# A change to a kernel

A Trainium2 kernel in Tile for eight cores. Each change is traced through the code before it is run; then its result is given, and at the end why.

## The inputs

From the reference program:

~~~python
D_MODEL = 1024
BATCH = 1
SEQ = 2048
DEPTH = 1
CHUNK = 64
Q_BLOCK = 128
DIFF_HEADS = 4
DIFF_HEAD_DIM = 64
DIFF_V_DIM = 2 * DIFF_HEAD_DIM
DIFF_WIDTH = DIFF_HEADS * DIFF_V_DIM
RET_HEADS = 4
RET_KEY_DIM = 64
RET_V_DIM = 128
RET_WIDTH = RET_HEADS * RET_V_DIM
MIX_WIDTH = DIFF_WIDTH + RET_WIDTH
D_FF = 2816
CONV_WIDTH = 3
EPS = 1e-6
IN_SPLIT = (DIFF_HEADS * 2 * DIFF_HEAD_DIM, DIFF_HEADS * 2 * DIFF_HEAD_DIM, DIFF_WIDTH,
            RET_HEADS * RET_KEY_DIM, RET_HEADS * RET_KEY_DIM, RET_WIDTH, RET_WIDTH)
IN_WIDTH = sum(IN_SPLIT)
kernel_name = "hymba_style_diffattn_retention_convffn"
_first_inputs = setup_float32
_narrow_inputs = setup_float32
~~~

The reference program's inputs, by name, type and shape, before any split over the cores:

~~~text
x: bfloat16 [1, 2048, 1024]
norm_mix_g: bfloat16 [1, 1024]
w_in: bfloat16 [1, 1024, 3072]
lambda_q1: bfloat16 [1, 64]
lambda_k1: bfloat16 [1, 64]
lambda_q2: bfloat16 [1, 64]
lambda_k2: bfloat16 [1, 64]
diff_subln_g: bfloat16 [1, 128]
ret_gn_g: bfloat16 [1, 512]
w_out: bfloat16 [1, 1024, 1024]
norm_ffn_g: bfloat16 [1, 1024]
w_up: bfloat16 [1, 1024, 5632]
conv_w: bfloat16 [1, 3, 2816]
conv_b: bfloat16 [1, 2816]
w_down: bfloat16 [1, 2816, 1024]
final_norm_g: bfloat16 [1024]
~~~

## The kernel

This version passes the check below. Parts that the changes do not touch are left out, as marked.

~~~python
import numpy as np
import concourse.bass as bass
import concourse.tile as tile
from concourse import mybir
from concourse.libnrt import PhysicalAddress, get_dma_mask_from_physical, logical_to_physical_core_id
from concourse.masks import make_identity
BF = mybir.dt.bfloat16
F32 = mybir.dt.float32
F16 = mybir.dt.float16
ACT = mybir.ActivationFunctionType
ALU = mybir.AluOpType
AX = mybir.AxisListType
GROUPS = [list(range(8))]
EPS = 1e-6
D = 1024
NF = 22
def input_shard_spec():
    return {}
def _tables():
    lg = np.log1p(-np.exp2(-5.0 - np.arange(4)))
    n = np.arange(128)
    same = (n[:, None] // 64) <= (n[None, :] // 64)
    intra = np.stack([np.exp(lg[h] * np.abs(n[:, None] - n[None, :])) * same for h in range(4)], 1)
    head = lambda hp: 2 * hp + (n // 64)
    rqdec = np.stack([np.exp(lg[head(hp)][:, None] * (n[None, :] + 1.0)) for hp in range(2)], 1)
    rkdec = np.exp(lg[None, :] * (127.0 - n[:, None]))
    g128 = np.stack([np.exp(lg[head(hp)] * 128.0) for hp in range(2)], 1)
    ret = np.concatenate([intra.reshape(128, -1), rqdec.reshape(128, -1), rkdec, g128], 1)
    dist = np.zeros((8, 128, 2, 8, 128), np.float64)
    i = n[:, None]
    j = n[None, :]
    for c in range(8):
        for tab, qb in enumerate((c, 8 + c)):
            for r in range(8):
                qp = 128 * qb + i
                kp = 128 * r + j
                ok = (kp // 64) <= (qp // 64)
                dist[c, :, tab, r, :] = np.where(ok, -np.abs(qp - kp), -1.0e30)
    lin = dist[:, :, 1].reshape(1024, 1024).astype(np.float16)
    msk = dist[:, :, 0].reshape(1024, 1024).astype(np.float32)
    return ret.astype(np.float32), lin, msk
def kernel(tc, ins, outs):
    nc = tc.nc
    out = outs[0]
    ret_np, lin_np, msk_np = _tables()
    ret_d = nc.inline_tensor(ret_np, name="ret_tab")
    lin_d = nc.inline_tensor(lin_np, name="lin_tab")
    msk_d = nc.inline_tensor(msk_np, name="msk_tab")
    x_d = ins["x"][0]
    win_d = ins["w_in"][0].rearrange("(k p) n -> p k n", p=128)
    wout_d = ins["w_out"][0].rearrange("(k p) n -> p k n", p=128)
    wup_d = ins["w_up"][0].rearrange("(k p) n -> p k n", p=128)
    wdn_d = ins["w_down"][0].rearrange("(k p) n -> p k n", p=128)
    from contextlib import ExitStack
    with ExitStack() as es:
        cp = es.enter_context(tc.tile_pool(name="const", bufs=1))
        sp = es.enter_context(tc.tile_pool(name="small", bufs=3))
        ar = es.enter_context(tc.tile_pool(name="arena", bufs=1))
        pa = es.enter_context(tc.tile_pool(name="psum", bufs=1, space=bass.MemoryType.PSUM))
        KB = 1024
        SLOT = [32 * KB + 8 * KB * i for i in range(10)]
        R1 = 112 * KB
        AT = R1 + 35 * KB
        G_OFF = [0, 16 * KB]
        def at_(shape, dt, name, off):
            return ar.tile(shape, dt, name=name, tag=name, offset=off)
        def bank(name, b, shape, dt=F32):
            return pa.tile(shape, dt, name=f"{name}{b}", tag=f"{name}{b}", offset=b * 2048)
        ops = []
        class Op:
            pass
        def op(eng, dur, prio, deps, fn, acq=(), rel=(), lat=0.1):
            x = Op()
            x.eng = (eng,) if isinstance(eng, str) else eng
            x.dur = dur if isinstance(dur, dict) else {e: dur for e in x.eng}
            x.prio, x.deps, x.fn, x.acq, x.rel, x.lat = prio, [d for d in deps if d is not None], fn, acq, rel, lat
            x.n = len(ops)
            x.done = None
            ops.append(x)
            return x
        xr = [cp.tile([128, D], BF, name=f"xr{t}") for t in range(2)]
        for arm in tc.SwitchCoreId([mybir.EngineType.SP], n=128):
            me = arm.logical % 8
            for t in range(2):
                nc.sync.dma_start(out=xr[t][:], in_=x_d[1024 * t + 128 * me:1024 * t + 128 * me + 128, :])
        spid = nc.sync.partition_id()
        vpid = nc.vector.partition_id()
        def dep(a, b, cls):
            tc.add_manual_dep(a.ins, b.ins.name, mybir.DependencyInfo(cls, mybir.DependencyReason.DATA), reason="issue order")
        def after(a, b):
            dep(a, b, mybir.DependencyClass.Sync)
        hist = []
        trig = [None]
        def big(dst, src):
            d = nc.sync.dma_start(out=dst, in_=src)
            if len(hist) >= 2:
                after(d, hist[-2])
            hist.append(d)
            if trig[0] is not None:
                after(d, trig[0])
                trig[0] = None
            return d
        W = {}
        def wload(nm, src, off):
            W[nm] = at_(list(src.shape), BF, "w_" + nm, off)
            return big(W[nm][:], src)
        vg = cp.tile([16, 128], BF, name="vg")
        nc.scalar.dma_start(out=vg[0:8, :], in_=ins["norm_mix_g"][0].rearrange("(k p) -> k p", p=128))
        nc.scalar.dma_start(out=vg[8:16, :], in_=ins["norm_ffn_g"][0].rearrange("(k p) -> k p", p=128))
        mhalf = cp.tile([128, 8], F32, name="mhalf")
        nc.gpsimd.memset(mhalf[:], -0.5)
        warm = cp.tile([128, 8], F32, name="warm")
        nc.scalar.activation(warm[:], mhalf[:], ACT.Exp)
        ident = cp.tile([128, 128], BF, name="ident")
        make_identity(nc, ident[:])
        vec = cp.tile([128, 128], BF, name="vec")
        OFF = {"dq": 0, "dk": 512, "dv": 1024, "rqk": 1536, "rv": 2048, "rg": 2560}
        wsrc = lambda nm: win_d[:, :, OFF[nm]:OFF[nm] + 512]
        for i, nm in enumerate(("dk", "dv", "dq")):
            wload(nm, wsrc(nm), SLOT[i])
        msk = cp.tile([128, 1024], F32, name="msk")
        lin = cp.tile([128, 1024], F16, name="lin")
        big(msk[:], msk_d[bass.ds(spid * 128, 128), :])
        dist = {(0, 0): msk[:], (1, 0): lin[:], (1, 1): msk[:]}
        rett = at_([128, 774], F32, "rett", R1)
        rgn = at_([128, 512], BF, "rgn", R1 + 3104)
        lamt = cp.tile([128, 4, 64], BF, name="lamt")
        gN = cp.tile([128, 16], F32, name="gN")
        pt = bank("tr", 6, [128, 1024], BF)
        nc.tensor.transpose(pt[:, 0:16], vg[:], ident[0:16, 0:16])
        nc.vector.tensor_copy(gN[:], pt[:, 0:16])
        lastpe = []
        def inorder(i):
            if lastpe is not None:
                if lastpe:
                    dep(i, lastpe[-1], mybir.DependencyClass.NoSync)
                lastpe.append(i)
        def busy_pe(n):
            z = bank("z", 4, [128, 512])
            for i in range(n):
                inorder(nc.tensor.matmul(z[:, 0:128], lhsT=ident[:], rhs=ident[:], start=True, stop=True))
        busy_pe(21)
        prev = []
        def rsqrt(src, n, eps, tag):
            v = sp.tile([128, 8], F32, name="v", tag="rv" + tag)
            first = nc.gpsimd.tensor_scalar(v[:, 0:n], src, eps, None, ALU.add)
            if prev and tag == "a":
                dep(first, prev[-1], mybir.DependencyClass.NoSync)
            r = sp.tile([128, 8], F32, name="r", tag="rr" + tag)
            prev.append(nc.gpsimd.tensor_tensor(r[:, 0:n], v[:, 0:n], mhalf[:, 0:n], ALU.pow))
            return r
        def transpose8(src, n=8, b=6):
            tr = bank("tr", b, [128, 1024], BF)
            for k in range(n):
                inorder(nc.tensor.transpose(tr[:, k * 128:(k + 1) * 128], src(k), ident[:]))
            return tr
        def gained(dst, tr, g_cols):
            nc.vector.tensor_tensor(dst, tr[:].rearrange("p (k q) -> p k q", k=8),
                                    g_cols.unsqueeze(2).broadcast_to([128, 8, 128]), ALU.mult)
        qT = cp.tile([128, 4, 256], BF, name="qT")
        gate = cp.tile([128, 2, 512], BF, name="gate")
        oT = [cp.tile([128, 8, 128], BF, name=f"oT{t}") for t in range(2)]
        G = [at_([128, 8, 1024], BF, f"G{t}", G_OFF[t]) for t in range(2)]
        o = R1 + 3104 + 1024
        def r1(shape, dt, name, nbytes, off=None):
            nonlocal o
            if off is None:
                off = o
                o += nbytes
            return at_(shape, dt, name, off)
        intra = rett[:, 0:512]
        rqdec = rett[:, 512:768].rearrange("p (h q) -> p h q", h=2)
        rkdec = rett[:, 768:772]
        g128 = rett[:, 772:774]
        hT = r1([128, 8, 256], BF, "hT", 4096)
        hoff = o
        hrow = [r1([128, D], BF, f"hrow{t}", 2048) for t in range(2)]
        koff = o
        kvm = [r1([128, 1024], BF, f"kvm{t}", 2048) for t in range(2)]
        rk = r1([128, 2, 256], BF, "rk", 1024)
        rks = r1([128, 2, 256], BF, "rks", 1024)
        rkT = r1([128, 2, 256], BF, "rkT", 1024)
        rv = r1([128, 2, 512], BF, "rv", 2048)
        stm = r1([128, 8, 64], BF, "stm", 1024)
        rcv = r1([128, 8, 64], BF, "rcv", 1024)
        cin = r1([128, 512], F32, "cin", 2048)
        dtab = r1([128, 512], F32, "dtab", 2048)
        sc = r1([128, 512], F32, "sc", 2048)
        sd = r1([128, 8, 64], BF, "sd", 1024)
        ssel = r1([128, 8, 64], BF, "ssel", 1024)
        th = r1([128, 512], BF, "th", 1024)
        hg = r1([128, 512], BF, "hg", 1024)
        assert o <= AT, o - R1
        for t in range(2):
            ss = sp.tile([128, 1], F32, name="ss", tag="ssa")
            if t == 0:
                nc.scalar.activation(hrow[t][:], xr[t][:], ACT.Square, scale=1.0 / 32, accum_out=ss[:])
            else:
                nc.vector.tensor_tensor_reduce(hrow[t][:], xr[t][:], xr[t][:], 1.0 / D, 0.0, ALU.mult, ALU.add, accum_out=ss[:])
            r = rsqrt(ss[:], 1, EPS, "a")
            sm = nc.vector.tensor_scalar_mul(hrow[t][:], xr[t][:], r[:, 0:1])
            tr2 = transpose8(lambda k: hrow[t][:, (k + 5) * 128:(k + 6) * 128], 3, b=2 + t)
            tr = transpose8(lambda k: hrow[t][:, k * 128:(k + 1) * 128], 5, b=6 + t)
            for k in range(5, 8):
                nc.scalar.mul(hT[:, k, t * 128:(t + 1) * 128], tr2[:, (k - 5) * 128:(k - 4) * 128], gN[:, k:k + 1])
            nc.vector.tensor_tensor(hT[:, 0:5, t * 128:(t + 1) * 128], tr[:, 0:640].rearrange("p (k q) -> p k q", k=5),
                                    gN[:, 0:5].unsqueeze(2).broadcast_to([128, 5, 128]), ALU.mult)
        busy_pe(3)
        lastpe = None
        def late(d):
            after(d, sm)
        rqp = r1([128, 4, 256], BF, "rqp", 0, hoff)
        rqd = r1([128, 4, 256], BF, "rqd", 0, hoff + 2048)
        late(nc.gpsimd.memset(vec[:], 0.0))
        for i, k in enumerate(("lambda_q1", "lambda_k1", "lambda_q2", "lambda_k2")):
            late(nc.gpsimd.dma_start(out=lamt[:, i, :], in_=ins[k][0].partition_broadcast(128)))
        late(nc.gpsimd.dma_start(out=hg[:], in_=ins["ret_gn_g"][0].partition_broadcast(128)))
        nc.gpsimd.tensor_scalar_mul(rgn[:], hg[:], 0.5)
        late(nc.sync.dma_start(out=vec[16:82, :], in_=ins["conv_w"][0].rearrange("w (k p) -> (w k) p", p=128)))
        late(nc.sync.dma_start(out=vec[82:104, :], in_=ins["conv_b"][0].rearrange("(k p) -> k p", p=128)))
        late(nc.sync.dma_start(out=vec[104:105, :], in_=ins["diff_subln_g"][:, :]))
        for z in (cin, dtab, rqp):
            late(nc.gpsimd.memset(z[:], 0.0))
        cin3 = cin[:].rearrange("p (h e b) -> p h e b", h=2, e=16)
        sc3 = sc[:].rearrange("p (h e b) -> p h e b", h=2, e=16)
        PEu = 0.24
        T0 = 14.0
        have = {nm: op("DMA", 0.0, -1, [], lambda: None) for nm in ("hT0", "hT1", "dk", "dv", "dq", "msk")}
        for nm, tm in (("hT0", 14.5), ("hT1", 15.5), ("dk", 15.0), ("dv", 18.2), ("dq", 21.5), ("msk", 23.5)):
            have[nm].done = tm
        V = {}
        def loader(nm, src, off, dur, prio, deps):
            have[nm] = op("DMA", dur, prio, deps, lambda: wload(nm, src, off), lat=2.0)
        def mmt(b):
            return bank("mm", b, [128, 512])
        def rows_mm(p, w, t, c0=0, n=512):
            for k in range(8):
                nc.tensor.matmul(p[:, 0:n], lhsT=hT[:, k, t * 128:(t + 1) * 128], rhs=w[:, k, c0:c0 + n],
                                 start=(k == 0), stop=(k == 7))
        def proj(key, nm, prio, t, deps=(), c0=0, n=512):
            def fn(b):
                V[key] = mmt(b["mm"])
                rows_mm(V[key], W[nm], t, c0, n)
            return op("PE", 8 * PEu * n / 512, prio, [have[nm], have[f"hT{t}"], *deps], fn, acq=("mm",))
        kvop = [None, None]
        kvpe = [None, None]
        kvc_ = [None, None]
        for t in range(2):
            def fdk(b, t=t):
                V["dk", t] = p = mmt(b["mm"])
                for h in range(4):
                    for k in range(8):
                        nc.tensor.matmul(p[:, h * 128:(h + 1) * 128], lhsT=W["dk"][:, k, h * 128:(h + 1) * 128],
                                         rhs=hT[:, k, t * 128:(t + 1) * 128], start=(k == 0), stop=(k == 7))
            e1 = op("PE", 2.0, t, [have["dk"], have[f"hT{t}"]], fdk, acq=("mm",))
            c1 = op("ACT", 0.5, t, [e1], lambda t=t: nc.scalar.copy(kvm[t][:, 0:512], V["dk", t][:]), rel=((e1, "mm"),))
            e2 = proj(("dv", t), "dv", t, t)
            kvpe[t] = e2
            def fdv(t=t):
                V["kvc", t] = nc.vector.tensor_copy(kvm[t][:, 512:1024], V["dv", t][:])
            c2 = op("DVE", 0.6, t, [e2], fdv, rel=((e2, "mm"),))
            def fkv(t=t):
                with tc.collective(replica_groups=GROUPS, shared_outs=[G[t][:]], sems=1, stream=f"kv{t}") as cc:
                    cc.remote_dma_broadcast_einops(G[t][:], kvm[t][:], remote_sem=cc.sems[0], repeat="R p f -> S p R f")
                    cc.wait_inc(cc.sems[0], 16, acquire=[G[t][:]], expected_ns=7000)
            kvc_[t] = [c1, c2]
            kvop[t] = op("DMA", 5.9, t + 2, [c1, c2], fkv, lat=1.5)
        loader("rqk", wsrc("rqk"), SLOT[3], 3.2, 2.1, kvc_[0])
        def frett():
            after(nc.sync.dma_start(out=rett[:], in_=ret_d[:, :]), V["kvc", 0])
            for hp in range(2):
                nc.gpsimd.tensor_scalar(dtab[:].rearrange("p (h e b) -> p h e b", h=2, e=16)[:, hp, :, 1:16],
                                        cin3[:, hp, :, 1:16], g128[:, hp:hp + 1], None, ALU.add)
        have["rett"] = op("DMA", 1.2, 2.0, kvc_[0], frett, lat=2.0)
        loader("rv", wsrc("rv"), SLOT[4], 3.2, 2.2, kvc_[0])
        loader("rg", wsrc("rg"), SLOT[5], 3.2, 3.1, kvc_[1])
        have["lin"] = op("DMA", 0.8, 3.05, kvc_[1], lambda: big(lin[:], lin_d[bass.ds(spid * 128, 128), :]), lat=2.0)
        rkop, rqop = [], []
        for t in range(2):
            e = proj(("rk", t), "rqk", 4, t, c0=256, n=256)
            c = op("ACT", 0.26, 4, [e], lambda t=t: nc.scalar.copy(rk[:, t, :], V["rk", t][:, 0:256]))
            def frks(t=t):
                p = V["rk", t]
                nc.vector.tensor_tensor(
                    rks[:, t, :].rearrange("p (h d) -> p h d", h=4), p[:, 0:256].rearrange("p (h d) -> p h d", h=4),
                    rkdec.unsqueeze(2).broadcast_to([128, 4, 64]), ALU.mult)
            c2 = op("DVE", 0.34, 4, [e, c, have["rett"]], frks, rel=((e, "mm"),))
            rkop.append((c, c2))
        def frq(b):
            V["rq"] = p = mmt(b["mm"])
            for hp in range(2):
                for k in range(8):
                    nc.tensor.matmul(p[:, hp * 256:(hp + 1) * 256], lhsT=W["rqk"][:, k, hp * 128:(hp + 1) * 128],
                                     rhs=hT[:, k, :], start=(k == 0), stop=(k == 7))
        rqe = op("PE", 2.0, 6, [have["rqk"], have["hT1"]], frq, acq=("mm",))
        def frqp():
            for hp in range(2):
                for a in range(2):
                    sl = slice(64 * a, 64 * a + 64)
                    nc.scalar.mul(rqp[sl, 2 * hp + a, :], V["rq"][sl, hp * 256:(hp + 1) * 256], 0.125)
        def frqd():
            nc.gpsimd.tensor_tensor(
                rqd[:].rearrange("p (h a) (t q) -> p h (a t) q", a=2, t=2), rqp[:].rearrange("p (h a) (t q) -> p h (a t) q", a=2, t=2),
                rqdec.unsqueeze(2).broadcast_to([128, 2, 4, 128]), ALU.mult)
        rq1 = op("ACT", 1.04, 5, [rqe], frqp, rel=((rqe, "mm"),))
        rq2 = op("POOL", 2.2, 5, [rq1, have["rett"]], frqd)
        dqop = []
        for hh in range(2):
            def fdq(b, hh=hh):
                V["dq", hh] = p = mmt(b["mm"])
                for h in (2 * hh, 2 * hh + 1):
                    for k in range(8):
                        nc.tensor.matmul(p[:, (h % 2) * 256:(h % 2 + 1) * 256], lhsT=W["dq"][:, k, h * 128:(h + 1) * 128],
                                         rhs=hT[:, k, :], start=(k == 0), stop=(k == 7))
            def fdqc(hh=hh):
                for h in (2 * hh, 2 * hh + 1):
                    nc.scalar.mul(qT[:, h, :], V["dq", hh][:, (h % 2) * 256:(h % 2 + 1) * 256], 0.125 * 2.0 ** (2 * (h + 1)))
            e = op("PE", 2.0, 3 + 3 * hh, [have["dq"], have["hT1"]], fdq, acq=("mm",))
            dqop.append(op("ACT", 0.6, 3 + 3 * hh, [e], fdqc, rel=((e, "mm"),)))
        def frkT(b):
            V["rkT"] = tr = bank("tr", 6, [128, 1024], BF)
            for t in range(2):
                for hp in range(2):
                    nc.tensor.transpose(tr[:, (hp * 2 + t) * 128:(hp * 2 + t + 1) * 128],
                                        rk[:, t, hp * 128:(hp + 1) * 128], ident[:])
# ... lines 326 to 336 left out
            def fst(b, t=t):
                V["st", t] = p = mmt(b["mm"])
                for hp in range(2):
                    nc.tensor.matmul(p[:, hp * 256:(hp + 1) * 256], lhsT=rks[:, t, hp * 128:(hp + 1) * 128],
                                     rhs=rv[:, t, hp * 256:(hp + 1) * 256], start=True, stop=True)
# ... lines 342 to 344 left out
            c2 = op("DVE", 0.35, 6, [e, c], lambda t=t: nc.vector.tensor_copy(stm5[64:128, :, t, :, :], p5(t)[64:128, :, :, 1, :]),
                    rel=((e, "mm"),))
            stop_ += [c, c2]
        def exch(dst, src):
            with tc.collective(replica_groups=GROUPS, shared_outs=[dst[:]], sems=1, stream="st") as cc:
                inc = cc.remote_dma_broadcast_einops(dst[:], src[:], remote_sem=cc.sems[0], rearrange="R p S f -> S p R f")
                trig[0] = cc.last_trigger
                cc.wait_inc(cc.sems[0], inc, acquire=[dst[:]], expected_ns=2000)
        x1 = op("DMA", 0.4, 0, stop_, lambda: exch(rcv, stm), lat=2.0)
        rcv5 = rcv[:].rearrange("p r (t h e) -> p r t h e", t=2, h=2)
        def fcin():
            nc.scalar.copy(cin3[:, :, :, 1:9], rcv5[:, :, 0, :, :].rearrange("p r h e -> p h e r"))
            nc.scalar.copy(cin3[:, :, :, 9:16], rcv5[:, 0:7, 1, :, :].rearrange("p r h e -> p h e r"))
        x2 = op("ACT", 0.7, 0, [x1], fcin)
        x3_ = op("DVE", 1.12, 0, [x2], lambda: nc.vector.tensor_tensor_scan(sc[:], dtab[:], cin[:], 0.0, ALU.mult, ALU.add))
        sd5 = sd[:].rearrange("p s (t h e) -> p s t h e", t=2, h=2)
        def fsd():
            for t in range(2):
                nc.scalar.copy(sd5[:, :, t, :, :].rearrange("p s h e -> p h e s"), sc3[:, :, :, 8 * t:8 * t + 8])
        x4 = op("ACT", 0.7, 0, [x3_], fsd)
        x5 = op("DMA", 0.4, 0, [x4], lambda: exch(ssel, sd), lat=2.0)
        ssel5 = ssel[:].rearrange("p r (t h e) -> p r t h e", t=2, h=2)
        vT = cp.tile([128, 128], F32, name="vT")
        gsub = cp.tile([128, 1], F32, name="gsub")
        lprod = cp.tile([128, 2, 64], F32, name="lprod")
        lsum = cp.tile([128, 2], F32, name="lsum")
        lexp = cp.tile([128, 2], F32, name="lexp")
        neglam = cp.tile([128, 1], F32, name="neglam")
        def fvT(b):
            V["vT"] = bank("tr", 6, [128, 1024], BF)
            nc.tensor.transpose(V["vT"][:, 0:128], vec[:], ident[:])
        def fvT2():
            nc.vector.tensor_copy(vT[:], V["vT"][:, 0:128])
            nc.vector.tensor_scalar_mul(gsub[:], vT[:, 104:105], 0.8)
            nc.vector.tensor_tensor(lprod[:], lamt[:, 0::2, :], lamt[:, 1::2, :], ALU.mult)
            nc.vector.reduce_sum(lsum[:], lprod[:], AX.X)
        have["vec"] = op("DMA", 0, -1, [], lambda: None)
        have["vec"].done = 25.0
        e = op("PE", 0.1, 5, [have["vec"]], fvT, acq=("tr",))
        e = op("DVE", 0.7, 5, [e], fvT2, rel=((e, "tr"),))
        e = op("ACT", 0.1, 5, [e], lambda: nc.scalar.activation(lexp[:], lsum[:], ACT.Exp))
        lamop = op("DVE", 0.1, 5, [e], lambda: nc.vector.tensor_scalar(
            neglam[:], lexp[:, 1:2], lexp[:, 0:1], -0.2, ALU.subtract, ALU.add))
        FT = [(0, 4), (4, 8), (8, 12), (12, 16), (16, 20), (20, 22)]
        HB = 2816
        bsrc = lambda i: wup_d[:, :, HB + FT[i][0] * 128:HB + FT[i][1] * 128]
        asrc = lambda i: wup_d[:, :, FT[i][0] * 128:FT[i][1] * 128]
        aob = cp.tile([128, 4, 128], BF, name="aob")
        expop = []
        def attention(t, P0):
            osb = {}
            ss = sp.tile([128, 4], F32, name="ass", tag="ass")
            l0s = sp.tile([128, 4], F32, name="l0s", tag="l0s")
            nch = t + 1
            last = []
            for h in range(4):
# ... lines 401 to 403 left out
                def alloc(h=h, st=st):
                    st["L"] = sp.tile([128, 2, 2], F32, name="L", tag="L")
                    st["Mx"] = sp.tile([128, 2, 2], F32, name="Mx", tag="Mx")
                    st["negm"] = sp.tile([128, 2], F32, name="negm", tag="negm")
                    st["Lt"] = sp.tile([128, 2], F32, name="Lt", tag="Lt")
                    st["cf"] = sp.tile([128, 2], F32, name="cf", tag="cf")
                ttr = {}
                for ch in range(nch):
                    def fqk(b, ch=ch, h=h, st=st):
                        if ch == 0:
                            alloc(h, st)
                        for comp in range(2):
                            st["s", comp, ch] = bank("s", 2 + 2 * b["s%d" % comp], [128, 1024])
                        for n in range(2):
                            for comp in range(2):
                                sl = slice(64 * comp, 64 * comp + 64)
                                nc.tensor.matmul(st["s", comp, ch][:, n * 512:(n + 1) * 512],
                                                 lhsT=qT[sl, h, t * 128:(t + 1) * 128],
                                                 rhs=G[ch][sl, 4 * n:4 * n + 4, h * 128:(h + 1) * 128],
                                                 start=True, stop=True)
                    e = op("PE", 0.7, pr - 0.5, [kvop[ch], dqop[h // 2]], fqk, acq=("s0", "s1"))
                    for comp in range(2):
                        def fttr(b, comp=comp, ch=ch, st=st, slope=slope):
                            st["S", comp, ch] = at_([128, 1024], F32, f"S{b['S']}", AT + 4 * KB * b["S"])
                            nc.vector.tensor_tensor_reduce(
                                st["S", comp, ch][:], st["s", comp, ch][:], dist[t, ch], slope, -3.0e38, ALU.add, ALU.max,
                                accum_out=st["Mx"][:, comp, ch:ch + 1])
                            if ch == nch - 1:
                                if nch == 2:
                                    nc.vector.tensor_reduce(st["negm"][:, comp:comp + 1], st["Mx"][:, comp, :], AX.X, ALU.max, negate=True)
                                else:
                                    nc.vector.tensor_scalar_mul(st["negm"][:, comp:comp + 1], st["Mx"][:, comp, 0:1], -1.0)
                        ttr[comp, ch] = op("DVE", 1.16, pr, [e, have["msk"] if t == 0 or ch == 1 else have["lin"]], fttr, acq=("S",),
                                           rel=((e, "s%d" % comp),))
                ex = {}
                for comp in range(2):
                    for ch in range(nch):
                        def fex(b, comp=comp, ch=ch, st=st):
                            st["P", comp, ch] = at_([128, 1024], BF, f"P{b['P']}", AT + 16 * KB + 2 * KB * b["P"])
                            nc.scalar.activation(st["P", comp, ch][:], st["S", comp, ch][:], ACT.Exp,
                                                 bias=st["negm"][:, comp:comp + 1], accum_out=st["L"][:, comp, ch:ch + 1])
# ... lines 445 to 447 left out
                def fcf(h=h, st=st):
                    if nch == 2:
                        nc.vector.tensor_tensor(st["Lt"][:], st["L"][:, :, 0], st["L"][:, :, 1], ALU.add)
                        l0, l1 = st["Lt"][:, 0:1], st["Lt"][:, 1:2]
                    else:
                        l0, l1 = st["L"][:, 0, 0:1], st["L"][:, 1, 0:1]
                    nc.vector.reciprocal(st["cf"][:, 0:1], l1)
                    nc.vector.scalar_tensor_tensor(st["cf"][:, 1:2], l0, st["cf"][:, 0:1], neglam[:], ALU.mult, ALU.mult)
                    nc.vector.scalar_tensor_tensor(l0s[:, h:h + 1], l0, EPS, l0, ALU.mult, ALU.mult)
                cfo = op("DVE", 0.4, pr - 0.2, list(ex.values()) + [lamop], fcf)
                av = None
                for ch in range(nch):
                    pool = t == 1 and ch == 0
                    def fcs(ch=ch, st=st):
                        nc.vector.tensor_scalar_mul(st["P", 1, ch][:], st["P", 1, ch][:], st["cf"][:, 1:2])
                    def fcomb(ch=ch, st=st, eng=nc.gpsimd if pool else nc.vector):
                        eng.tensor_tensor(st["P", 0, ch][:], st["P", 0, ch][:], st["P", 1, ch][:], ALU.add)
                    cb = op("DVE", 0.4, pr - 0.2, [cfo], fcs)
                    cb = op("POOL" if pool else "DVE", 2.15 if pool else 0.62, pr - 0.2, [cb], fcomb, rel=((ex[1, ch], "P"),))
                    def ftr(b, ch=ch, st=st):
                        st["tr", ch] = transpose8(lambda j: st["P", 0, ch][:, j * 128:(j + 1) * 128])
                    te = op("PE", 0.7, pr - 0.4, [cb], ftr, acq=("tr",), rel=((ex[0, ch], "P"),))
                    def fev(b, eng, ch=ch, st=st):
                        st["at", ch] = at_([128, 1024], BF, f"at{b['at']}", AT + 30 * KB + 2 * KB * b["at"])
                        (nc.scalar.copy if eng == "ACT" else nc.vector.tensor_copy)(st["at", ch][:], st["tr", ch][:])
                    ev = op(("ACT", "DVE"), {"ACT": 0.9, "DVE": 0.6}, pr - 0.3, [te], fev, acq=("at",), rel=((te, "tr"),))
                    def fav(b, ch=ch, h=h, st=st):
                        if ch == 0:
                            st["o"] = bank("o", 7, [128, 512])
                        for j in range(8):
                            nc.tensor.matmul(st["o"][:, 0:128], lhsT=st["at", ch][:, j * 128:(j + 1) * 128],
                                             rhs=G[ch][:, j, 512 + h * 128:512 + (h + 1) * 128],
                                             start=(ch == 0 and j == 0), stop=(ch == nch - 1 and j == 7))
# ... lines 481 to 483 left out
                def fos(h=h, st=st):
                    if "t" not in osb:
                        osb["t"] = at_([128, 4, 128], F32, "osb", AT + 34 * KB)
                    nc.scalar.copy(osb["t"][:, h, :], st["o"][:, 0:128])
                    junk = sp.tile([128, 128], BF, name="jk", tag="jk", bufs=1)
                    nc.scalar.activation(junk[:], osb["t"][:, h, :], ACT.Square, scale=128.0 ** -0.5, accum_out=ss[:, h:h + 1])
                hd = op("ACT", 0.45, pr - 0.3, [av], fos, rel=((av0, "o"),))
                def f1p(h=h, st=st):
                    st["r"] = sp.tile([128, 1], F32, name="ar", tag="ar")
                    nc.gpsimd.tensor_tensor(st["r"][:], ss[:, h:h + 1], l0s[:, h:h + 1], ALU.add)
                    nc.gpsimd.tensor_tensor(st["r"][:], st["r"][:], mhalf[:, 0:1], ALU.pow)
                e = op("POOL", 0.7, pr, [hd], f1p, lat=0.2)
                last.append(op("DVE", 0.2, pr - 0.4, [e], lambda h=h, st=st: nc.vector.tensor_scalar_mul(
                    aob[:, h, :], osb["t"][:, h, :], st["r"][:, 0:1])))
# ... lines 498 to 500 left out
                def f2(b, q=q):
                    V["ao", t, q] = transpose8(lambda h: aob[:, 2 * q + h, :], 2)
# ... lines 503 to 506 left out
            endop = op("ACT", 0.0, pr, outs_, lambda: None)
            return endop
        def retention_out(t, P0, tail):
            rge = proj(("rg", t), "rg", P0, t)
            c = op("ACT", 0.48, P0, [rge] + tail, lambda: nc.scalar.activation(th[:], V["rg", t][:], ACT.Tanh, scale=0.5))
            def fg():
                nc.vector.scalar_tensor_tensor(gate[:, t, :], th[:], 1.0, V["rg", t][:], ALU.add, ALU.mult)
            go = op("DVE", 0.6, P0, [c], fg, rel=((rge, "mm"),))
            go = op("POOL", 1.2, P0, [go], lambda: nc.gpsimd.tensor_tensor(gate[:, t, :], gate[:, t, :], rgn[:], ALU.mult))
            def fs(b):
                V["rs", t] = p = mmt(b["mm"])
                for h in range(4):
                    nc.tensor.matmul(p[:, h * 128:(h + 1) * 128], lhsT=rkT[:, h // 2, t * 128:(t + 1) * 128],
                                     rhs=rqp[:, h, t * 128:(t + 1) * 128], start=True, stop=True)
            e = op("PE", 0.4, P0, [rkTop, rq1], fs, acq=("mm",))
            pc = op("DVE", 0.6, P0, [e, have["rett"]], lambda: nc.vector.tensor_tensor(prt[:, t, :], V["rs", t][:], intra, ALU.mult),
                    rel=((e, "mm"),))
            def fpv(b):
                V["ro", t] = p = mmt(b["mm"])
                for h in range(4):
                    nc.tensor.matmul(p[:, h * 128:(h + 1) * 128], lhsT=prt[:, t, h * 128:(h + 1) * 128],
                                     rhs=rv[:, t, h * 128:(h + 1) * 128], start=True, stop=False)
                    nc.tensor.matmul(p[:, h * 128:(h + 1) * 128], lhsT=rqd[:, h, t * 128:(t + 1) * 128],
                                     rhs=ssel5[:, :, t, h // 2, :], start=False, stop=True)
            e = op("PE", 0.9, P0, [pc, x5, rq2], fpv, acq=("mm",))
            mv = sp.tile([128, 4, 2], F32, name="mv", tag="mv")
            def fbn():
                for h in range(4):
                    st = sp.tile([128, 6], F32, name="st", tag="st")
                    nc.vector.bn_stats(st[:], V["ro", t][:, h * 128:(h + 1) * 128])
                    nc.vector.bn_aggr(mv[:, h, :], st[:])
            c = op("DVE", 1.1, P0, [e], fbn)
            def fr():
                V["rr", t] = rsqrt(mv[:, :, 1], 4, EPS, "g")
                V["rm", t] = sp.tile([128, 4], F32, name="rm", tag="rm")
            pw = op("POOL", 1.3, P0, [c], fr)
            pw = op("DVE", 0.1, P0, [pw], lambda: nc.vector.scalar_tensor_tensor(
                V["rm", t][:], mv[:, :, 0], -1.0, V["rr", t][:, 0:4], ALU.mult, ALU.mult))
            def fo():
                for h in range(4):
                    nc.scalar.activation(rob[:, h, :], V["ro", t][:, h * 128:(h + 1) * 128], ACT.Identity,
                                         bias=V["rm", t][:, h:h + 1], scale=V["rr", t][:, h:h + 1])
            c = op("ACT", 1.16, P0, [pw, lz] + tail, fo, rel=((e, "mm"),))
            c = op("DVE", 0.36, P0, [c, go], lambda: nc.vector.tensor_tensor(
                rob[:].rearrange("p h e -> p (h e)"), rob[:].rearrange("p h e -> p (h e)"), gate[:, t, :], ALU.mult))
            def ft(b):
                V["rt", t] = transpose8(lambda h: rob[:, h, :], 4)
            e = op("PE", 0.45, P0, [c], ft, acq=("tr",))
            return op(("ACT", "DVE"), {"ACT": 0.5, "DVE": 0.4}, P0, [e],
                      lambda eng: (nc.scalar.copy if eng == "ACT" else nc.vector.tensor_copy)(
                          oT[t][:, 4:8, :].rearrange("p a b -> p (a b)"), V["rt", t][:, 0:512]), rel=((e, "tr"),))
        attA = attention(0, 10)
        rob = None
        prt = at_([128, 2, 512], BF, "prt", AT + 28 * KB)
        lazy = {}
        def fl():
            nonlocal rob
            rob = r1([128, 4, 128], BF, "rob", 0, koff)
# ... lines 565 to 567 left out
        for i in range(2):
            loader(f"wo{i}", wout_d[:, 4 * i:4 * i + 4, :], SLOT[6 + i], 3.2, 4 + i * 0.1, kvc_[1])
        bslot = [SLOT[8], SLOT[9], SLOT[0], SLOT[1], SLOT[2], SLOT[3]]
        freed = {2: kvpe[1], 3: kvpe[1], 4: dqop[1], 5: rqe}
        for i in range(6):
            loader(f"b{i}", bsrc(i), bslot[i], 3.2 if i < 5 else 1.6, 5 + i * 0.1, [freed.get(i)] + kvc_[1])
        loader("a0", asrc(0), SLOT[4], 3.2, 6.0, [rvop[1]])
        loader("a5", asrc(5), SLOT[3] + 4096, 1.6, 6.1, [rqe])
        loader("a1", asrc(1), SLOT[5], 3.2, 6.2, [retB])
        loader("a2", asrc(2), R1, 3.2, 6.3, [retB])
        loader("a3", asrc(3), R1 + 8 * KB, 3.2, 6.4, [retB])
        F = {}
        FW = NF * 128
        def falloc():
            nonlocal o
            o = R1 + 16 * KB
            F["h2T"] = [r1([128, 8, 130], BF, f"h2T{t}", 2080) for t in range(2)]
            F["foff"] = o
            F["hrow2"] = r1([128, D], BF, "hrow2", 2048)
            F["halo"] = [r1([128, 9, 16], BF, f"halo{t}", 288) for t in range(2)]
            F["halm"] = [r1([128, 16], BF, f"halm{t}", 32) for t in range(2)]
            F["bt"] = [r1([128, FW], BF, "bt0", 5632), None]
            F["ct"] = [r1([128, FW], BF, "ct0", 5632), None]
            assert o <= AT, o - R1
            nc.gpsimd.memset(F["halo"][0][:, 0, :], 0.0)
        fal = op("POOL", 0.05, 13, [retB], falloc)
        def out_proj(t, P0, deps):
            xs = []
            for n in range(2):
                def fm(b, n=n):
                    V["op", t, n] = p = mmt(b["mm"])
                    for k in range(8):
                        kk = (k + 4) % 8
                        nc.tensor.matmul(p[:], lhsT=oT[t][:, kk, :], rhs=W[f"wo{kk // 4}"][:, kk % 4, n * 512:(n + 1) * 512],
                                         start=(k == 0), stop=(k == 7))
                e = op("PE", 2.0, P0, deps + [have["wo0"], have["wo1"]], fm, acq=("mm",))
                xs.append(op("DVE", 0.6, P0, [e], lambda n=n: nc.vector.tensor_tensor(
                    xr[t][:, n * 512:(n + 1) * 512], V["op", t, n][:], xr[t][:, n * 512:(n + 1) * 512], ALU.add), rel=((e, "mm"),)))
            ss = sp.tile([128, 1], F32, name="ss", tag="ssb")
            e = op("ACT", 1.04, P0, xs + [fal], lambda: nc.scalar.activation(F["hrow2"][:], xr[t][:], ACT.Square, scale=1.0 / 32, accum_out=ss[:]))
            def fr():
                V["nr", t] = rsqrt(ss[:], 1, EPS, "b")
            e = op("POOL", 0.8, P0, [e], fr)
            e = op("DVE", 0.4, P0, [e], lambda: nc.vector.tensor_scalar_mul(F["hrow2"][:], xr[t][:], V["nr", t][:, 0:1]))
            def ft(b):
                V["nt", t] = transpose8(lambda k: F["hrow2"][:, k * 128:(k + 1) * 128])
            e = op("PE", 0.7, P0, [e], ft, acq=("tr",))
            def fg():
                gained(F["h2T"][t][:, :, 2:130], V["nt", t], gN[:, 8:16])
                nc.vector.tensor_copy(F["halm"][t][:].rearrange("p (k q) -> p k q", k=8), F["h2T"][t][:, :, 128:130])
            hb = op("DVE", 1.25, P0, [e], fg, rel=((e, "tr"),))
            def fx():
                dst = F["halo"][t][:, 1:9, :]
                with tc.collective(replica_groups=GROUPS, shared_outs=[dst], sems=1, stream=f"halo{t}") as cc:
                    cc.remote_dma_broadcast_einops(dst, F["halm"][t][:], remote_sem=cc.sems[0], repeat="R p f -> S p R f")
                    trig[0] = cc.last_trigger
                    cc.wait_inc(cc.sems[0], 16, acquire=[dst], expected_ns=2000)
            e = op("DMA", 0.1, 0, [hb], fx, lat=2.2)
            def fh():
                if t == 1:
                    nc.vector.tensor_copy(F["halo"][1][:, 0, :], F["halo"][0][:, 8, :])
                nc.vector.tensor_copy(F["h2T"][t][:, :, 0:2],
                                      F["halo"][t][:, bass.ds(vpid, 1), :].rearrange("p o (k q) -> p (o k) q", k=8))
            return hb, op("DVE", 0.15, P0, [e], fh)
        def ffn(t, P0, hb, ha, extra):
            bops, aops = [], []
            for i in range(6):
                f0, f1 = FT[i]
                def fb(b, i=i, f0=f0, f1=f1):
                    V["fb", t, i] = p = mmt(b["mm"])
                    for f in range(f0, f1):
                        for k in range(8):
                            nc.tensor.matmul(p[:, (f - f0) * 128:(f - f0 + 1) * 128],
                                             lhsT=W[f"b{i}"][:, k, (f - f0) * 128:(f - f0 + 1) * 128],
                                             rhs=F["h2T"][t][:, k, 2:130], start=(k == 0), stop=(k == 7))
                e = op("PE", 0.53 * (f1 - f0), P0 + 0.1 * i, [hb, have[f"b{i}"]] + extra, fb, acq=("mm",))
                n = (f1 - f0) * 128
                bops.append(op(("ACT", "DVE"), {"ACT": n / 512 * 0.4 + 0.15, "DVE": n / 512 * 0.53 + 0.07}, P0, [e],
# ... lines 646 to 648 left out
            for j, i in enumerate((0, 5, 1, 2, 3, 4)):
                f0, f1 = FT[i]
                for g0, g1 in ((f0, f0 + 2), (f0 + 2, f1)):
                    if g0 >= g1:
                        continue
                    def fa(b, i=i, g0=g0, g1=g1, f0=f0):
                        V["fa", t, g0] = p = mmt(b["mm"])
                        for f in range(g0, g1):
                            c0 = (f - g0) * 130
                            for k in range(8):
                                nc.tensor.matmul(p[:, c0:c0 + 130], lhsT=W[f"a{i}"][:, k, (f - f0) * 128:(f - f0 + 1) * 128],
                                                 rhs=F["h2T"][t][:, k, :], start=(k == 0), stop=(k == 7))
                    e = op("PE", 0.54 * (g1 - g0), P0 + 1 + 0.1 * j, [ha, have[f"a{i}"]] + extra, fa, acq=("mm",))
                    def fci(g0=g0, g1=g1):
                        for f in range(g0, g1):
                            c0 = (f - g0) * 130
                            nc.scalar.activation(F["ct"][t][:, f * 128:(f + 1) * 128], V["fa", t, g0][:, c0 + 2:c0 + 130],
                                                 ACT.Identity, bias=vT[:, 82 + f:83 + f],
                                                 scale=vT[:, 16 + 44 + f:16 + 44 + f + 1])
                    c = op("ACT", 0.3 * (g1 - g0), P0 + 1, [e], fci)
                    def fcv(g0=g0, g1=g1):
                        for f in range(g0, g1):
                            c0 = (f - g0) * 130
                            p = V["fa", t, g0]
                            cs = F["ct"][t][:, f * 128:(f + 1) * 128]
                            nc.vector.scalar_tensor_tensor(cs, p[:, c0 + 1:c0 + 129], vT[:, 16 + 22 + f:16 + 22 + f + 1], cs, ALU.mult, ALU.add)
                            nc.vector.scalar_tensor_tensor(cs, p[:, c0:c0 + 128], vT[:, 16 + f:16 + f + 1], cs, ALU.mult, ALU.add)
                    aops.append(op("DVE", 0.53 * (g1 - g0), P0 + 1, [c], fcv, rel=((e, "mm"),)))
                    pend.setdefault(i, []).append(aops[-1])
            gl = []
            for i in (0, 5, 1, 2, 3, 4):
                f0, f1 = FT[i]
                def fge(f0=f0, f1=f1):
                    sl = F["ct"][t][:, f0 * 128:f1 * 128]
                    nc.scalar.activation(sl, sl, ACT.Gelu_apprx_tanh)
                def fgm(f0=f0, f1=f1):
                    sl = F["ct"][t][:, f0 * 128:f1 * 128]
                    nc.vector.tensor_tensor(sl, sl, F["bt"][t][:, f0 * 128:f1 * 128], ALU.mult)
                g = op("ACT", 0.2 + 0.42 * (f1 - f0) / 4, P0 + 2, pend[i] + expop, fge)
                gl.append(op("DVE", 0.35, P0 + 2, [g, bops[i]], fgm))
            return gl
        hbA, haA = out_proj(0, 14, [attA, retA])
        attB = attention(1, 20)
        hbB, haB = out_proj(1, 19, [attB, retB])
        loader("a4", asrc(4), AT, 3.2, 6.5, [attB])
        glA = ffn(0, 30, hbA, haA, [])
        def balloc():
            F["ct"][1] = at_([128, FW], BF, "ct1", AT + 8 * KB)
            F["bt"][1] = at_([128, FW], BF, "bt1", AT + 8 * KB + 5632)
        bal = op("POOL", 0.0, 1, [attB], balloc, acq=("s1", "o"))
        moreb = bal
        def ffng():
            F["fng"] = at_([128, D], BF, "fng", F["foff"])
            nc.gpsimd.dma_start(out=F["fng"][:], in_=ins["final_norm_g"][:].partition_broadcast(128))
        fgo = op("POOL", 0.5, 60, [hbB], ffng)
        glB = ffn(1, 40, hbB, haB, [bal])
        wdo = [0, 8 * KB, 16 * KB, 24 * KB, SLOT[6], AT + 8 * KB + 2 * 5632]
        for i, ((a, b), off) in enumerate(zip(FT, wdo)):
            loader(f"d{i}", wdn_d[:, a:b, :], off, 3.2 if i < 5 else 1.6, 7 + 0.1 * i, [attB] if i != 4 else [hbB])
        def down(t, P0, gl, prev):
            x3 = {}
# ... lines 710 to 714 left out
            for n in range(2):
                e = e00
                for gi, i in enumerate(order):
                    f0, f1 = FT[i]
                    def fd(b, n=n, gi=gi, f0=f0, f1=f1, i=i):
                        if n == 0 and gi == 0:
                            V["dn", t] = bank("s", 2 + 2 * b["s0"], [128, 1024])
                        for f in range(f0, f1):
                            nc.tensor.matmul(V["dn", t][:, n * 512:(n + 1) * 512], lhsT=F["ct"][t][:, f * 128:(f + 1) * 128],
                                             rhs=W[f"d{i}"][:, f - f0, n * 512:(n + 1) * 512],
                                             start=(gi == 0 and f == f0), stop=(gi == 5 and f == f1 - 1))
                    e0 = e
                    e = op("PE", 0.26 * (f1 - f0), P0 + n, [ready[i], have[f"d{i}"], e], fd,
                           acq=("s0",) if n == 0 and gi == 0 else ())
                    if n == 0 and gi == 0:
                        e00 = e
                es_.append(e)
            ss = sp.tile([128, 2], F32, name="ss2", tag="ssf")
            def fadd(n):
                if n == 0:
                    V["x3", t] = at_([128, D], F32, "x3", SLOT[7])
                    V["x3g", t] = at_([128, D], F32, "x3g", SLOT[3])
                    V["obf", t] = at_([128, D], BF, f"obf{t}", SLOT[7] + 4096 + 2048 * t)
                sl = slice(n * 512, n * 512 + 512)
                nc.vector.tensor_tensor(V["x3", t][:, sl], V["dn", t][:, sl], xr[t][:, sl], ALU.add)
            def fsq(n):
                sl = slice(n * 512, n * 512 + 512)
                nc.scalar.activation(V["obf", t][:, sl], V["x3", t][:, sl], ACT.Square, scale=1.0 / 32, accum_out=ss[:, n:n + 1])
            def fgn(n):
                sl = slice(n * 512, n * 512 + 512)
                nc.vector.tensor_tensor(V["x3g", t][:, sl], V["x3", t][:, sl], F["fng"][:, sl], ALU.mult)
            def fv0():
                V["v0", t] = sp.tile([128, 1], F32, name="fv", tag="fv")
                nc.gpsimd.tensor_scalar(V["v0", t][:], ss[:, 0:1], EPS, None, ALU.add)
# ... lines 749 to 756 left out
            def fr():
                V["fr", t] = sp.tile([128, 1], F32, name="fr", tag="fr")
                nc.gpsimd.tensor_tensor(V["v0", t][:], ss[:, 1:2], V["v0", t][:], ALU.add)
                nc.gpsimd.tensor_tensor(V["fr", t][:], V["v0", t][:], mhalf[:, 0:1], ALU.pow)
            e = op("POOL", 0.7, P0, sq, fr)
            c1 = op("DVE", 0.4, P0, [e] + sg, lambda: nc.vector.tensor_scalar_mul(
                V["obf", t][:, 0:640], V["x3g", t][:, 0:640], V["fr", t][:]))
            c = op("ACT", 0.45, P0, [e] + sg, lambda: nc.scalar.mul(
                V["obf", t][:, 640:1024], V["x3g", t][:, 640:1024], V["fr", t][:]))
            def fout():
                if t == 1:
                    return gather0()
                GO = at_([128, 8, D], BF, "GO0", SLOT[8])
                with tc.collective(replica_groups=GROUPS, shared_outs=[GO[:]], sems=1, stream=f"out{t}") as cc:
                    cc.remote_dma_broadcast_einops(GO[:], V["obf", t][:], remote_sem=cc.sems[0], repeat="R p f -> S p R f")
                    cc.wait_inc(cc.sems[0], 16, acquire=[GO[:]], expected_ns=7000)
                for q in range(4):
                    eng = nc.sync
                    eng.dma_start(out=out[0, t * 1024 + 256 * q:t * 1024 + 256 * q + 256, :].rearrange("(r p) f -> p r f", p=128),
                                  in_=GO[:, 2 * q:2 * q + 2, :])
            op("DMA", 8.0, 80 + t, [c, c1, gz] + upl, fout)
            return c
        upl = glB
        GB = {}
        def gzero():
            GB["a"] = at_([128, 4, D], BF, "GOa", SLOT[0])
            GB["b"] = [at_([128, 4, 512], BF, f"GOb{i}", SLOT[1] + 4096 * i) for i in range(2)]
            nc.gpsimd.memset(GB["a"][:], 0.0)
            for z in GB["b"]:
                nc.gpsimd.memset(z[:], 0.0)
        gz = op("POOL", 9.0, 45, glB, gzero)
        def gather0():
            obf, ga, gb = V["obf", 1], GB["a"], GB["b"]
            nbits = lambda ms: sum(bin(m).count("1") for m in ms)
            with tc.collective(replica_groups=GROUPS, shared_outs=[ga[:], gb[0][:], gb[1][:]], sems=3, stream="out1") as cc:
                for arm in tc.SwitchCoreId([mybir.EngineType.Pool], n=128):
# ... lines 793 to 796 left out
                    def send(dst, src, sem):
                        cc.remote_dma(dst, src, remote_sem=cc.sems[sem], pid=to.pnc, routing_id=to.rid, dma_engine_mask=masks[me])
# ... lines 799 to 803 left out
                    else:
                        cc.wait_entry_barrier(synchronizes=[ga[:]])
                        cc.wait_inc(cc.sems[0], nbits(masks[1:4]), acquire=[ga[:]], expected_ns=1500)
                        for i in range(2):
                            cc.wait_inc(cc.sems[1 + i], nbits(masks[4:]), acquire=[gb[i][:]], expected_ns=2500)
            nc.sync.dma_start(out=out[0, 1024:1152, :], in_=obf[:])
            nc.sync.dma_start(out=out[0, 1152:1536, :].rearrange("(r p) f -> p r f", p=128), in_=ga[:, 1:4, :])
            for i in range(2):
                nc.sync.dma_start(out=out[0, 1536:2048, 512 * i:512 * i + 512].rearrange("(r p) f -> p r f", p=128), in_=gb[i][:])
        dA = down(0, 50, glA, [])
        down(1, 60, glB, [dA])
        import heapq
        HOLD = 0.5
        free = {"mm": [0, 1], "s0": [0], "s1": [1], "tr": [0], "o": [0], "S": [0, 1, 2, 3], "P": list(range(6)), "at": [0, 1]}
        held = {}
        busy = {e: 0.0 for e in ("PE", "ACT", "DVE", "POOL", "DMA")}
        rel_at = []
        todo = [x for x in ops if x.done is None]
        order = []
        now = T0
        while todo:
# ... lines 825 to 827 left out
            for eng in busy:
# ... lines 829 to 855 left out
                busy[eng] = end
                x.done = end + x.lat
                for src, r_ in x.rel:
                    rel_at.append((end + 0.05, r_, held.pop((src.n, r_))))
# ... lines 860 to 867 left out
        ET = mybir.EngineType
# ... lines 869 to 879 left out
~~~

## The check

Each version is built for the chip and then run in the instruction-level simulator with its race detector on. The run must end, and the outputs must be finite and agree with the reference within bounds. A version can fail by a data race, a semaphore race, a deadlock, NaN or inf, wrong values, a read of memory that it has not written, or a refusal by the build. The simulator fills memory that was never written with NaN and refuses most reads of bytes that still belong to an earlier tile. Tile gives a tile its slot at its first write; tiles of one tag take their slots in the order in which the code first writes them, while other ready work may be reordered; a deadlock over slots is found when the kernel is built. The race detector takes semaphore waits and drains, with what follows from them, as order. Queue order serves between TensorE's matmuls and transposes, except in the row-tile case below; on another engine it does not order a compute instruction's write after an earlier compute instruction's read, whatever the distance. It also counts as data races, when nothing orders them, two engines on one PSUM bank and 32-partition quadrant, reads included; two matmuls from different row tiles of one tiling mode into one bank and quadrant; and two Pool instructions in which different Q7 cores both read or both write the same 16 partitions, the cores being counted from each operand's start partition. A wait on an engine's compute instruction covers its earlier compute instructions. Most reads of SBUF or PSUM bytes last written under another tensor's name are refused, padding included.

## Change 1, to the kernel above

~~~diff
--- before.py
+++ after.py
@@ -25,7 +25,8 @@
     rqdec = np.stack([np.exp(lg[head(hp)][:, None] * (n[None, :] + 1.0)) for hp in range(2)], 1)
     rkdec = np.exp(lg[None, :] * (127.0 - n[:, None]))
     g128 = np.stack([np.exp(lg[head(hp)] * 128.0) for hp in range(2)], 1)
-    ret = np.concatenate([intra.reshape(128, -1), rqdec.reshape(128, -1), rkdec, g128], 1)
+    ret = np.concatenate([intra.reshape(128, -1), rqdec.reshape(128, -1)], 1).astype(np.float16)
+    retf = np.concatenate([rkdec, g128], 1).astype(np.float32)
     dist = np.zeros((8, 128, 2, 8, 128), np.float64)
     i = n[:, None]
     j = n[None, :]
@@ -35,15 +36,16 @@
                 qp = 128 * qb + i
                 kp = 128 * r + j
                 ok = (kp // 64) <= (qp // 64)
-                dist[c, :, tab, r, :] = np.where(ok, -np.abs(qp - kp), -1.0e30)
+                dist[c, :, tab, r, :] = np.where(ok, -np.abs(qp - kp), -np.inf)
     lin = dist[:, :, 1].reshape(1024, 1024).astype(np.float16)
-    msk = dist[:, :, 0].reshape(1024, 1024).astype(np.float32)
-    return ret.astype(np.float32), lin, msk
+    msk = dist[:, :, 0].reshape(1024, 1024).astype(np.float16)
+    return ret, retf, lin, msk
 def kernel(tc, ins, outs):
     nc = tc.nc
     out = outs[0]
-    ret_np, lin_np, msk_np = _tables()
+    ret_np, retf_np, lin_np, msk_np = _tables()
     ret_d = nc.inline_tensor(ret_np, name="ret_tab")
+    retf_d = nc.inline_tensor(retf_np, name="retf_tab")
     lin_d = nc.inline_tensor(lin_np, name="lin_tab")
     msk_d = nc.inline_tensor(msk_np, name="msk_tab")
     x_d = ins["x"][0]
@@ -118,11 +120,12 @@
         wsrc = lambda nm: win_d[:, :, OFF[nm]:OFF[nm] + 512]
         for i, nm in enumerate(("dk", "dv", "dq")):
             wload(nm, wsrc(nm), SLOT[i])
-        msk = cp.tile([128, 1024], F32, name="msk")
+        wload("rqk", wsrc("rqk"), SLOT[3])
+        msk = cp.tile([128, 1024], F16, name="msk")
         lin = cp.tile([128, 1024], F16, name="lin")
-        big(msk[:], msk_d[bass.ds(spid * 128, 128), :])
         dist = {(0, 0): msk[:], (1, 0): lin[:], (1, 1): msk[:]}
-        rett = at_([128, 774], F32, "rett", R1)
+        rett = at_([128, 768], F16, "rett", R1)
+        retf = at_([128, 6], F32, "retf", R1 + 1536)
         rgn = at_([128, 512], BF, "rgn", R1 + 3104)
         lamt = cp.tile([128, 4, 64], BF, name="lamt")
         gN = cp.tile([128, 16], F32, name="gN")
@@ -170,8 +173,8 @@
             return at_(shape, dt, name, off)
         intra = rett[:, 0:512]
         rqdec = rett[:, 512:768].rearrange("p (h q) -> p h q", h=2)
-        rkdec = rett[:, 768:772]
-        g128 = rett[:, 772:774]
+        rkdec = retf[:, 0:4]
+        g128 = retf[:, 4:6]
         hT = r1([128, 8, 256], BF, "hT", 4096)
         hoff = o
         hrow = [r1([128, D], BF, f"hrow{t}", 2048) for t in range(2)]
@@ -225,8 +228,8 @@
         sc3 = sc[:].rearrange("p (h e b) -> p h e b", h=2, e=16)
         PEu = 0.24
         T0 = 14.0
-        have = {nm: op("DMA", 0.0, -1, [], lambda: None) for nm in ("hT0", "hT1", "dk", "dv", "dq", "msk")}
-        for nm, tm in (("hT0", 14.5), ("hT1", 15.5), ("dk", 15.0), ("dv", 18.2), ("dq", 21.5), ("msk", 23.5)):
+        have = {nm: op("DMA", 0.0, -1, [], lambda: None) for nm in ("hT0", "hT1", "dk", "dv", "dq", "rqk")}
+        for nm, tm in (("hT0", 14.5), ("hT1", 15.5), ("dk", 15.0), ("dv", 18.2), ("dq", 21.5), ("rqk", 26.0)):
             have[nm].done = tm
         V = {}
         def loader(nm, src, off, dur, prio, deps):
@@ -265,13 +268,16 @@
                     cc.wait_inc(cc.sems[0], 16, acquire=[G[t][:]], expected_ns=7000)
             kvc_[t] = [c1, c2]
             kvop[t] = op("DMA", 5.9, t + 2, [c1, c2], fkv, lat=1.5)
-        loader("rqk", wsrc("rqk"), SLOT[3], 3.2, 2.1, kvc_[0])
+        def fmsk():
+            after(nc.sync.dma_start(out=msk[:], in_=msk_d[bass.ds(spid * 128, 128), :]), V["kvc", 0])
+        have["msk"] = op("DMA", 0.8, 2.0, kvc_[0], fmsk, lat=2.0)
         def frett():
-            after(nc.sync.dma_start(out=rett[:], in_=ret_d[:, :]), V["kvc", 0])
+            nc.sync.dma_start(out=rett[:], in_=ret_d[:, :])
+            nc.sync.dma_start(out=retf[:], in_=retf_d[:, :])
             for hp in range(2):
                 nc.gpsimd.tensor_scalar(dtab[:].rearrange("p (h e b) -> p h e b", h=2, e=16)[:, hp, :, 1:16],
                                         cin3[:, hp, :, 1:16], g128[:, hp:hp + 1], None, ALU.add)
-        have["rett"] = op("DMA", 1.2, 2.0, kvc_[0], frett, lat=2.0)
+        have["rett"] = op("DMA", 0.6, 2.0, kvc_[0], frett, lat=2.0)
         loader("rv", wsrc("rv"), SLOT[4], 3.2, 2.2, kvc_[0])
         loader("rg", wsrc("rg"), SLOT[5], 3.2, 3.1, kvc_[1])
         have["lin"] = op("DMA", 0.8, 3.05, kvc_[1], lambda: big(lin[:], lin_d[bass.ds(spid * 128, 128), :]), lat=2.0)
~~~

### Trace

1. The diff, hunk by hunk.
- Hunk 1: `ret` shrinks to [128, 768] float16 (`intra`, `rqdec`). A new `retf` [128, 6] float32 holds `rkdec` and `g128`.
- Hunk 2: the masked value becomes `-np.inf` instead of `-1.0e30`. `msk` becomes float16. A new DRAM constant `retf_d` appears.
- Hunk 3: `rqk` is loaded early through `big` into `SLOT[3]`. The `msk` tile becomes F16 and its early load goes. `rett` is F16 at `R1`, `retf` is F32 at `R1 + 1536`.
- Hunk 4: `rkdec` and `g128` become views of `retf`.
- Hunk 5: `have` swaps the preset `"msk"` for `"rqk"`, done at 26.0.
- Hunk 6: the `rqk` loader goes. `fmsk` loads `msk` after `V["kvc", 0]`. `frett` loses its `after` edge and loads two tiles.

2. Do the new arena tiles overlap anything? `rett` takes 768 × 2 = 1536 bytes, `R1` to `R1 + 1536`. `retf` takes 24 bytes, `R1 + 1536` to `R1 + 1560`. `R1` = 114688, so 116224 is a multiple of 4 and of 32. `rgn` starts at `R1 + 3104`. The later tenant `w_a2` (`R1` to `R1 + 8 KB`) covers both tiles. Its loader is emitted after `retB`, behind the readers of `intra`. Both new tiles lie inside the 3096 bytes of the old `rett`. No overlap of live tiles arises.

3. Is `SLOT[3]` free for the early `rqk` load? `SLOT[3]` = 32 KB + 24 KB = 56 KB. The tile [128, 8, 512] bf16 takes 8192 bytes and ends at 64 KB = `SLOT[4]`. No tile before it uses those bytes. In `big` it is the fourth DMA, so `after(d, hist[-2])` makes it wait for the `dv` load, the position that `msk` held before. The next tenants `b5` and `a5` depend on `rqe`, unchanged. `W["rqk"]` exists before `rows_mm` and `frq` are traced. The slot is clean.

4. Who writes `msk` before its first read? The reader is `fttr`, whose op depends on `have["msk"] if t == 0 or ch == 1`. `have["msk"]` is now assigned in hunk 6, before `attention(0, 10)` is called, so the key exists. The list scheduler emits `fttr` only after `fmsk` has been emitted. The DMA writes all of `msk[:]` from rows `spid * 128` onward, F16 to F16, so no cast is asked of the sync queue. Tile adds the read-after-write wait from the DMA to the Vector read. `V["kvc", 0]` is set by `fdv`, which is `c2` in `kvc_[0]`, a dependency of the op. The write precedes the read.

5. Does dropping `after` in `frett` free a hazard? The edge tied the table load to the copy into `kvm[0]`, a different tile at a different offset. The bytes `R1` to `R1 + 1560` have no earlier tenant. The readers are the Pool `tensor_scalar` on `g128`, traced after both DMAs, `frks` and `frqd`, which depend on `have["rett"]`, and `pc`, which does too. The edge only shaped DMA traffic, and no data order leaves with it.

6. Are the new operands legal? `g128[:, hp:hp + 1]` stays an F32 pointer scalar, at `R1 + 1552` for hp = 0 and `R1 + 1556` for hp = 1. `rkdec` stays F32 against a PSUM input. `intra` is now an F16 SBUF input on Vector beside one PSUM input. F16 inputs to `tensor_tensor_reduce` already occur through `lin`. `frqd` on GpSimd now multiplies bf16 `rqp` by F16 `rqdec`, all in SBUF. On mixed 16-bit input types for GpSimd the Trainium skill does not say more than that the elementwise path computes in fp32. A refusal here remains a small open risk.

7. Is F16 precise enough for the tables? The smallest `rqdec` value is (31/32)^128 = exp(−4.064) ≈ 0.0172, a normal F16 number with relative error under 2^-11, finer than the bf16 of `rqd` and `prt`. The finite distances in `msk` are integers: for core c, |128c + i − 128r − j| ≤ 1023, exact in F16. For `lin`, qp runs from 1024 to 2047 and kp from 0 to 1023, so every entry is allowed and the distance is at most 2047, below 2048. `lin` holds no infinity and is unchanged. Precision closes.

8. Where does `-np.inf` go? For core 0, `tab` 0: row i = 0 has qp // 64 = 0, so keys 64 to 1023 are masked, 960 of 1024 entries. Row i = 64 has 896 masked. For core 3, row 0 has qp = 384, chunk 6, so keys 448 to 1023 are masked. For core 7, rows 0 to 63 have qp // 64 = 14, so keys 960 to 1023 are masked, and rows 64 to 127 have none. Every core therefore loads infinities into `msk`.
The consumer is `tensor_tensor_reduce(st["S"...], st["s"...], dist[t, ch], slope, -3.0e38, ALU.add, ALU.max, ...)`. The add gives finite + (−inf) = −inf. The line that defines `slope` is left out. The q scale `2.0 ** (2 * (h + 1))` points to a positive factor, which keeps −inf. The F32 tile `S` then holds −inf in every masked column, for (t, ch) = (0, 0) and (1, 1), all four heads and both components. Before the change these entries were near −1e30 × `slope`, finite. The infinity on the way is certain on every schedule.

9. Does it turn into NaN or reach the output? Each row has its diagonal key at distance 0, so `Mx` is finite and `negm` is finite. `fex` runs `ACT.Exp` with `bias=st["negm"]`, so x′ = −inf + finite = −inf. The Trainium skill, "ScalarE: Activation LUTs", states that exp maps −Inf to 0, measured, with the special case applied after the affine step. `P` is then 0 in masked columns, the same as before, and `L` is a finite positive sum. No inf − inf and no 0 × inf appears in the printed lines, since `P` and not `S` feeds the later multiplies. Arithmetic alone would leave the outputs finite and right.

10. Weighing. Steps 2 to 7 found no race, overlap, unwritten read or precision loss. The only open refusal risk is the mixed-type Pool multiply. Step 8 found a certain event: the DMA in `fmsk` moves −inf into SBUF, the Vector instruction reads it and writes −inf into `S`, and the Exp reads it again. Step 9 shows the final output would survive, so a pass is possible if only outputs are inspected; the riskiest access is then the Exp on `S`, closed by the special result of 0. The listed failure counts an inf on the way, and the passing code avoids infinities with `-1.0e30` and `-3.0e38`. The forecast is a stop on a non-finite value, at the `msk` load or the first `fttr`.

Verdict before the run: it produces NaN or inf (chance of passing: 40 in 100).

### Result

The version produced NaN or inf.

~~~text
concourse.bass_interp.WorkerFailure: Worker process crashed during simulation: 1 (exit code 1), 2 (exit code 1), 3 (exit code 1), 4 (exit code 1), 5 (exit code 1), 6 (exit code 1), 7 (exit code 1), 8 (exit code 1)
Worker 1 raised bass_rust.NonfiniteError: msk_tab has 118784 nonfinite elements, 90.625%
(The other workers' errors are in this exception's `raised`, and on stderr.)
~~~

## Trying a fix

Step 8 found it. Its core 0 counts give 64 × 960 + 64 × 896 = 118784 infinities in `msk_tab`'s 128 × 1024 slice, the 90.625% that worker 1 reports. The `-np.inf` line is the fault; float16 needs a finite mask, at most 65504 in magnitude.

~~~diff
--- before.py
+++ after.py
@@ -37,5 +37,5 @@
                 kp = 128 * r + j
                 ok = (kp // 64) <= (qp // 64)
-                dist[c, :, tab, r, :] = np.where(ok, -np.abs(qp - kp), -np.inf)
+                dist[c, :, tab, r, :] = np.where(ok, -np.abs(qp - kp), -65504.0)
     lin = dist[:, :, 1].reshape(1024, 1024).astype(np.float16)
     msk = dist[:, :, 0].reshape(1024, 1024).astype(np.float16)
~~~

The value -65504 is finite and exact in float16, so `msk_tab` and `S` stay finite. The new risk is masking strength: the factor 2^(2(h+1)) in qT makes `slope` likely its inverse, at least 1/256, which leaves about -256 before Exp. That underflows to zero for scores of ordinary size. No tile, offset or dependency moves. The mixed bf16 and float16 Pool multiply in `frqd` remains unproven, as does the rounding of the tables, but both look sound. Chance of passing: 86 in 100.

The patched version passed the check.

The run confirms that a finite mask passes and that the mixed-type Pool multiply in `frqd` builds and stays within bounds; the patched version was not run on a chip. The patch cures the fault and keeps both float16 tables and the early `rqk` load. It gives up masking strength: the reach of about -256 before Exp rests on a guess at the left-out `slope`, and larger score gaps were not shown safe.

## Why change 1 failed

The rule comes from the message: it names `msk_tab`, and its count and percentage fit one core's 128 × 1024 slice and not the whole 1024 × 1024 table. The simulator refuses the non-finite elements where the `msk` load reads that slice, whatever later arithmetic would do with them. What protected these lines before was a finite `-1.0e30` held in float32. That number lies beyond float16's range, so narrowing `msk` called for a new finite constant and not for `-np.inf`.

On a chip no harm is shown, and only the checker objects.

The trace in hindsight. Step 8 decided it: it followed `-np.inf` into `msk` on every core.

Step 10 left the stop open, "at the `msk` load or the first `fttr`"; the name `msk_tab` and the count over one core's slice point to the load. The −inf in `S` (step 8) and the finite outputs (step 9) were not run. Both rested on a guessed positive `slope`, whose line is left out. Step 10's doubt whether only outputs are inspected is settled: the values read from the table were refused. The mixed-type Pool multiply doubted in step 6 built, and the patched version keeps it.

To carry over. When a mask table is narrowed to float16 and its large negative constant is replaced, check whether any loaded element is infinite. The simulator refuses the read of such elements even where the later exp would turn them into 0.
